# A change to a kernel

A Trainium2 kernel in Tile for eight cores. Each change is traced through the code before it is run; then its result is given, and at the end why.

## The inputs

From the reference program:

~~~python
D_MODEL = 2048
BATCH = 1
SEQ = 1024
DEPTH = 1
MIX_WIDTH = D_MODEL
DA_HEADS = 8
DA_HEAD_DIM = 64
DA_WIDTH = DA_HEADS * 2 * DA_HEAD_DIM
GDN_HEADS = 8
GDN_HEAD_DIM = 128
GDN_WIDTH = GDN_HEADS * GDN_HEAD_DIM
CONV_K = 4
GDN_CHUNK = 64
Q_BLOCK = 128
REL_BUCKETS = 32
REL_MAX_DIST = 128
RMS_EPS = 1e-6
NEG_INF = -1e30
IN_COLS = 4 * DA_WIDTH + 4 * GDN_WIDTH + 2 * GDN_HEADS
kernel_name = "hymba_diffattn_gdn_hybrid"
_drawn_inputs = setup_float32
def setup_float32(seed: int = 0) -> dict:
    key = jax.random.key(0)
    ks = jax.random.split(key, 16)
    f32 = jnp.float32
    x = jax.random.normal(ks[0], (BATCH, SEQ, D_MODEL), f32)
    norm_w = 1.0 + 0.02 * jax.random.normal(ks[1], (DEPTH, D_MODEL), f32)
    w_in = jax.random.normal(ks[2], (DEPTH, D_MODEL, IN_COLS), f32) * (D_MODEL ** -0.5)
    w_out = jax.random.normal(ks[3], (DEPTH, MIX_WIDTH, D_MODEL), f32) * (MIX_WIDTH ** -0.5)
    lambda_q1 = 0.1 * jax.random.normal(ks[4], (DEPTH, DA_HEAD_DIM), f32)
    lambda_k1 = 0.1 * jax.random.normal(ks[5], (DEPTH, DA_HEAD_DIM), f32)
    lambda_q2 = 0.1 * jax.random.normal(ks[6], (DEPTH, DA_HEAD_DIM), f32)
    lambda_k2 = 0.1 * jax.random.normal(ks[7], (DEPTH, DA_HEAD_DIM), f32)
    da_subln_w = 1.0 + 0.02 * jax.random.normal(ks[8], (DEPTH, 2 * DA_HEAD_DIM), f32)
    rel_bias = 0.5 * jax.random.normal(ks[9], (REL_BUCKETS, DA_HEADS), f32)
    conv_w = jax.random.normal(ks[10], (DEPTH, CONV_K, 3 * GDN_WIDTH), f32) * (CONV_K ** -0.5)
    a_log = jnp.log(jax.random.uniform(ks[11], (DEPTH, GDN_HEADS), f32, 1.0, 16.0))
    dt_bias = 0.1 * jax.random.normal(ks[12], (DEPTH, GDN_HEADS), f32)
    gdn_norm_w = 1.0 + 0.02 * jax.random.normal(ks[13], (DEPTH, GDN_HEAD_DIM), f32)
    final_norm_w = 1.0 + 0.02 * jax.random.normal(ks[14], (D_MODEL,), f32)
    return {"x": x, "norm_w": norm_w, "w_in": w_in, "w_out": w_out,
            "lambda_q1": lambda_q1, "lambda_k1": lambda_k1, "lambda_q2": lambda_q2, "lambda_k2": lambda_k2,
            "da_subln_w": da_subln_w, "rel_bias": rel_bias, "conv_w": conv_w, "a_log": a_log,
            "dt_bias": dt_bias, "gdn_norm_w": gdn_norm_w, "final_norm_w": final_norm_w}
def setup_float32(seed=0):
    import zlib
    import numpy as np
    out = dict(_drawn_inputs(seed))
    spreads = {}
    factors = {'norm_w': 3.085,
     'lambda_k1': 5.876,
     'lambda_q2': 6.25,
     'da_subln_w': 8.0,
     'dt_bias': 8.0,
     'gdn_norm_w': 8.0,
     'final_norm_w': 2.785}
    for name, (base, spread) in spreads.items():
        noise = np.random.default_rng([zlib.crc32(name.encode()), seed]).standard_normal(out[name].shape)
        drawn = base * np.exp(spread * noise) if base else spread * noise
        out[name] = __import__('jax').numpy.asarray(drawn.astype(out[name].dtype))
    for name, factor in factors.items():
        out[name] = (out[name] * factor).astype(out[name].dtype)
    return out
def setup_inputs():
    return {k: jnp.asarray(v).astype(jnp.bfloat16) for k, v in setup_float32(0).items()}
~~~

## The kernel

This version passes the check below.

~~~python
import math
import numpy as np
import ml_dtypes
import concourse.bass as bass
import concourse.tile as tile
from concourse import mybir
BF = mybir.dt.bfloat16
F32 = mybir.dt.float32
ALU = mybir.AluOpType
ACT = mybir.ActivationFunctionType
AX = mybir.AxisListType
T = 1024
D = 2048
KT = 16
NB = 8
EPS = 1e-6
LAMBDA_INIT = 0.8 - 0.6 * math.exp(-0.3 * 0)
CORES = ("core_a", "core_b", "hbm")
GROUPS = [list(range(8))]
NXP = 4
PIECES = [(0, 1), (2, 3), (4, 5), (6,), (7,)]
MASKED = -1e30
def input_shard_spec():
    return {
        "w_out": (None, None, CORES),
        "rel_bias": (None, CORES),
        "a_log": (None, CORES),
        "dt_bias": (None, CORES),
        "final_norm_w": (CORES,),
    }
def _bucket(n):
    n = np.maximum(n, 0)
    large = 16 + (np.log(np.maximum(n, 16).astype(np.float32) / np.float32(16)) / np.float32(math.log(128 / 16)) * np.float32(16)).astype(np.int32)
    large = np.minimum(large, 31)
    return np.where(n < 16, n, large)
def _consts():
    p = np.arange(128)
    ident = np.eye(128, dtype=np.float32)
    upper = (p[:, None] <= p[None, :]).astype(np.float32)
    masks = [((p[:, None] // 16 == p[None, :] // 16) & (p[:, None] > p[None, :]))]
    for b in (16, 32, 64):
        masks.append((p[:, None] // (2 * b) == p[None, :] // (2 * b)) & (p[:, None] // b > p[None, :] // b))
    causal = np.where(p[:, None] >= p[None, :], 0.0, MASKED)
    place = np.zeros((128, 2, 192), np.float32)
    place[p, p // 64, 64 + p % 64] = 1.0
    place = place.reshape(128, 384)
    f = np.concatenate([ident, np.ones((128, 128)), upper, causal], axis=1).astype(np.float32)
    b = np.concatenate([ident, np.ones((128, 128)), place, ident[::-1]] + [m for m in masks] + [m.T for m in masks], axis=1).astype(ml_dtypes.bfloat16)
    m = np.arange(1152)
    dist = 1023 - m
    oh = np.zeros((33, 1152), np.float32)
    bk = _bucket(dist)
    ok = dist >= 0
    oh[bk[ok], m[ok]] = 1.0
    oh[32, m[~ok]] = 1.0
    return f, b, oh.astype(ml_dtypes.bfloat16)
def kernel(tc, ins, outs):
    nc = tc.nc
    x = ins["x"][0, :, :]
    w_in = ins["w_in"][0, :, :]
    w_out = ins["w_out"][0, :, :]
    out = outs[0][0, :, :]
    cf_np, cb_np, oh_np = _consts()
    cf_d = nc.inline_tensor(cf_np, name="cf_const")
    cb_d = nc.inline_tensor(cb_np, name="cb_const")
    oh_d = nc.inline_tensor(oh_np, name="oh_const")
    rb_d = nc.dram_tensor("rb_scratch", [1, 1152], BF)
    pid = nc.partition_id()
    import contextlib
    es = contextlib.ExitStack()
    with es:
        const = es.enter_context(tc.sbuf_pool(name="const", bufs=1))
        big = es.enter_context(tc.sbuf_pool(name="big", bufs=1))
        wk = es.enter_context(tc.sbuf_pool(name="wk", bufs=2))
        psum = es.enter_context(tc.psum_pool(name="psum", bufs=2))
        ees = contextlib.ExitStack()
        early = ees.enter_context(tc.sbuf_pool(name="early", bufs=1))
        wv = w_in[:, 0:8192].rearrange("(k p) (s c) -> p k s c", p=128, s=8)
        wg = early.tile([128, KT, 3, 128], BF, name="wg")
        wqk = big.tile([128, KT, 2, 128], BF, name="wqk", tag="wqk")
        wx = big.tile([128, KT, 3, 128], BF, name="wx")
        wab = early.tile([128, KT, 16], BF, name="wab")
        xg0 = [big.tile([128, 8, 4, 64], BF, name=f"xg0{j}", tag=f"xg0{j}") for j in range(NXP)]
        xg1 = [big.tile([128, 8, 8, 64], BF, name=f"xg1{j}") for j in range(2)]
        xo = early.tile([128, D], BF, name="xo")
        xTo = early.tile([128, 2, KT, 64], BF, name="xTo")
        def xsl(kt, h, r0, r1):
            if h:
                return xg1[kt // 8][:, r0:r1, kt % 8, :]
            return xg0[kt // 4][:, r0:r1, kt % 4, :]
        def xrhs(kt, h):
            return xsl(kt, h, 0, 8)
        def wsec(dst, s0, s1, d0, k0, k1):
            for s in range(s0, s1):
                nc.sync.dma_start(out=dst[:, k0:k1, d0 + s - s0, :], in_=wv[:, k0:k1, s, bass.ds(pid * 128, 128)])
        cb = const.tile([128, 11 * 128 + 384], BF, name="cb")
        ident = cb[:, 0:128]
        onesb = cb[:, 128:256]
        place = cb[:, 256:640].rearrange("p (h c) -> p h c", h=2)
        flip = cb[:, 640:768]
        masks = [cb[:, 768 + i * 128:896 + i * 128] for i in range(4)]
        masksT = [cb[:, 1280 + i * 128:1408 + i * 128] for i in range(4)]
        cf = const.tile([128, 512], F32, name="cf")
        identf, onesf, upperf, causal = (cf[:, i * 128:(i + 1) * 128] for i in range(4))
        vrow = const.tile([32, 128], BF, name="vrow")
        nc.vector.memset(vrow[:], 0.0)
        for h in range(2):
            nc.sync.dma_start(out=xo[h * 64:(h + 1) * 64, :], in_=x[bass.ds(pid * 64 + h * 512, 64), :])
        nc.scalar.dma_start(out=cb[:, 0:128], in_=cb_d[:, 0:128])
        nc.scalar.dma_start(out=vrow[0:16, :], in_=ins["norm_w"][0, :].rearrange("(k p) -> k p", p=128))
        wsec(wg, 4, 7, 0, 0, 4)
        nc.scalar.dma_start(out=wab[:], in_=w_in[:, 8192:8208].rearrange("(k p) c -> p k c", p=128))
        nc.scalar.dma_start(out=vrow[16:28, :], in_=ins["conv_w"][0, :, :].rearrange("j (s c) -> (j s) c", c=1024)[:, bass.ds(pid * 128, 128)])
        nc.scalar.dma_start(out=vrow[28:29, :], in_=ins["da_subln_w"][:, :])
        nc.scalar.dma_start(out=vrow[29:30, :], in_=ins["gdn_norm_w"][:, :])
        ad = const.tile([128, 2], BF, name="ad")
        nc.scalar.dma_start(out=ad[:, 0:1], in_=ins["a_log"][:, :].to_broadcast([128, 1]))
        nc.scalar.dma_start(out=ad[:, 1:2], in_=ins["dt_bias"][:, :].to_broadcast([128, 1]))
        neghalf = const.tile([128, 16], F32, name="neghalf")
        nc.gpsimd.memset(neghalf[:], -0.5)
        sqo = big.tile([128, KT, 2, 128], BF, name="sqo", tag="wqk")
        rown = const.tile([128, 4], F32, name="rown")
        nc.scalar.activation(sqo[:, 0:8, :, :].rearrange("p a b c -> p (a b c)"), xo[:], ACT.Square, accum_out=rown[:, 0:1])
        nc.gpsimd.tensor_scalar(rown[:, 1:2], rown[:, 0:1], 1.0 / D, EPS, ALU.mult, ALU.add)
        nc.gpsimd.tensor_tensor(rown[:, 2:3], rown[:, 1:2], neghalf[:, 0:1], ALU.pow)
        wsec(wg, 4, 7, 0, 4, 8)
        nc.sync.dma_start(out=cb[:, 128:640], in_=cb_d[:, 128:640])
        nc.sync.dma_start(out=cf[:, 0:256], in_=cf_d[:, 0:256])
        wsec(wg, 4, 7, 0, 8, 12)
        wsec(wg, 4, 7, 0, 12, 16)
        nc.sync.dma_start(out=cf[:, 256:], in_=cf_d[:, 256:])
        nc.sync.dma_start(out=cb[:, 640:], in_=cb_d[:, 640:])
        lamv = const.tile([128, 4, 64], BF, name="lamv")
        for i, n in enumerate(("lambda_q1", "lambda_k1", "lambda_q2", "lambda_k2")):
            nc.sync.dma_start(out=lamv[:, i, :], in_=ins[n][0:1, :].to_broadcast([128, 64]))
        fw = const.tile([128, 256], BF, name="fw")
        nc.sync.dma_start(out=fw[:], in_=ins["final_norm_w"][:].unsqueeze(0).to_broadcast([128, 256]))
        rbt = const.tile([33, 1], BF, name="rbt")
        nc.vector.memset(rbt[:], MASKED)
        nc.sync.dma_start(out=rbt[0:32, :], in_=ins["rel_bias"][:, :])
        oht = early.tile([33, 1152], BF, name="oht")
        nc.sync.dma_start(out=oht[:], in_=oh_d[:, :])
        pe_order = tc.manual_schedule(engines={mybir.EngineType.PE})
        pe_order.__enter__()
        vt = const.tile([128, 32], F32, name="vt")
        vt_ps = psum.tile([128, 16], BF, name="vt_ps", tag="sc")
        nc.tensor.transpose(vt_ps[:], vrow[0:16, :], ident[0:16, 0:16])
        nc.vector.tensor_copy(vt[:, 0:16], vt_ps[:])
        arecv = const.tile([128, 8, 6], BF, name="arecv")
        asend = const.tile([128, 8, 6], BF, name="asend")
        def own(k0):
            tp = psum.tile([128, 4, 128], BF, name="tpo", tag="sc")
            for k in range(4):
                nc.tensor.transpose(tp[:, k, :], xo[:, (k0 + k) * 128:(k0 + k + 1) * 128], ident)
            nc.vector.tensor_tensor(xTo[:, :, k0:k0 + 4, :], tp[:].rearrange("p k (h t) -> p h k t", h=2), vt[:, k0:k0 + 4].unsqueeze(1).unsqueeze(3).to_broadcast([128, 2, 4, 64]), ALU.mult)
        acc = [[None] * 3, [None] * 3]
        def p1(h, s, kt):
            if kt == 0:
                acc[h][s] = psum.tile([128, 512], F32, name="acc", tag="gd1" if (h, s) in ((0, 2), (1, 1)) else "pj")
            nc.tensor.matmul(acc[h][s][:].rearrange("p (a b) -> p a b", b=64), lhsT=wg[:, kt, s, :], rhs=xrhs(kt, h), start=kt == 0, stop=kt == KT - 1)
        with tc.collective(replica_groups=GROUPS, shared_outs=[t[:] for t in xg0 + xg1] + [arecv[:]], sems=NXP + 3) as cc:
            for j in range(NXP):
                own(4 * j)
                inc = cc.remote_dma_broadcast_einops(xg0[j][:], xTo[:, 0, 4 * j:4 * j + 4, :], remote_sem=cc.sems[j], repeat="R p k t -> S p R k t")
                cc.wait_inc(cc.sems[j], inc, acquire=[xg0[j][:]])
            vt_ps2 = psum.tile([128, 32], BF, name="vt_ps2", tag="sc")
            nc.tensor.transpose(vt_ps2[:], vrow[:], ident[0:32, 0:32])
            nc.vector.tensor_copy(vt[:, 16:32], vt_ps2[:, 16:32])
            nc.vector.tensor_scalar(vt[:, 28:29], vt[:, 28:29], 1.0 - LAMBDA_INIT, None, ALU.mult)
            abo_ps = psum.tile([128, 16], F32, name="abo_ps", tag="gd0")
            for kt in range(KT):
                for h in range(2):
                    nc.tensor.matmul(abo_ps[h * 64:h * 64 + 64, :], lhsT=xTo[:, h, kt, :], rhs=wab[:, kt, :], start=kt == 0, stop=kt == KT - 1)
            abo = const.tile([128, 8, 3], F32, name="abo")
            nc.vector.tensor_scalar(abo[:, :, 0:2], abo_ps[:].rearrange("p (j h) -> p h j", j=2), rown[:, 2:3], None, ALU.mult)
            nc.vector.tensor_copy(abo[:, :, 2:3], rown[:, 2:3].unsqueeze(1).to_broadcast([128, 8, 1]))
            nc.vector.tensor_copy(asend[:, :, 0:3], abo[:])
            nc.vector.tensor_tensor(asend[:, :, 3:6], abo[:], asend[:, :, 0:3], ALU.subtract)
            dgw = [[None] * 4 for _ in range(3)]
            for s in (1, 0, 2):
                for j in range(4):
                    d = early.tile([128, 128], BF, name=f"dgw{s}{j}")
                    nc.vector.tensor_scalar(d[:], ident, vt[:, 16 + 3 * j + s:17 + 3 * j + s], None, ALU.mult)
                    dgw[s][j] = d
            inc = cc.remote_dma_broadcast_einops(arecv[:], asend[:], remote_sem=cc.sems[NXP], rearrange="R p S f -> S p R f")
            cc.wait_inc(cc.sems[NXP], inc, acquire=[arecv[:]])
            for j in range(2):
                inc = cc.remote_dma_broadcast_einops(xg1[j][:], xTo[:, 1, 8 * j:8 * j + 8, :], remote_sem=cc.sems[NXP + 1 + j], repeat="R p k t -> S p R k t")
                cc.wait_inc(cc.sems[NXP + 1 + j], inc, acquire=[xg1[j][:]])
        for w, n in ((wqk, 2), (wx, 3)):
            for i in range(n):
                nc.vector.tensor_copy(w[:, 0, i, 0:1], arecv[:, 0, 0:1])
        wsec(wqk, 0, 2, 0, 0, KT)
        wsec(wx, 2, 4, 0, 0, KT)
        wsec(wx, 7, 8, 2, 0, KT)
        for kt in range(KT - 2):
            for s in range(3):
                p1(0, s, kt)
        rstd_bc = big.tile([128, T], F32, name="rstd_bc")
        def rstd_row(h):
            rb_ps = psum.tile([128, 512], F32, name="rb_ps", tag="gd0")
            for l in range(2):
                dg = early.tile([128, 8, 64], BF, name="dg", bufs=2)
                nc.vector.tensor_tensor(dg[:], place[:, h, 64:128].unsqueeze(1).to_broadcast([128, 8, 64]), arecv[:, :, 2 + 3 * l:3 + 3 * l].to_broadcast([128, 8, 64]), ALU.mult)
                nc.tensor.matmul(rb_ps[:].rearrange("p (r i) -> p r i", r=8), lhsT=onesb, rhs=dg[:], start=l == 0, stop=l == 1)
            nc.scalar.copy(rstd_bc[:, h * 512:(h + 1) * 512], rb_ps[:])
        rstd_row(0)
        sel = psum.tile([128, 2, 4, 6], F32, name="sel", tag="sc")
        for h in range(2):
            nc.tensor.matmul(sel[:, h, :, :], lhsT=place[:, h, 64:192], rhs=arecv[:, 0::2, :], start=True, stop=False)
            nc.tensor.matmul(sel[:, h, :, :], lhsT=place[:, h, 0:128], rhs=arecv[:, 1::2, :], start=False, stop=True)
        abr = const.tile([128, NB, 6], F32, name="abr")
        nc.vector.tensor_copy(abr[:], sel[:].rearrange("p h b f -> p (h b) f"))
        nc.vector.tensor_tensor(abr[:, :, 0:3], abr[:, :, 0:3], abr[:, :, 3:6], ALU.add)
        ab = abr[:, :, 0:2]
        rstd = const.tile([128, NB], F32, name="rstd")
        nc.vector.tensor_copy(rstd[:], abr[:, :, 2])
        pre = [early.tile([128, T + 3], BF, name=f"pre{s}") for s in range(3)]
        for s in range(3):
            nc.gpsimd.memset(pre[s][:, 0:3], 0.0)
        G = [{}, {}]
        def conv(g, fill):
            d = G[g]
            tag = f"gd{g}"
            for s in (1, 0, 2):
                nc.vector.tensor_tensor(pre[s][:, 3 + g * 512:3 + (g + 1) * 512], acc[g][s][:], rstd_bc[:, g * 512:(g + 1) * 512], ALU.mult)
            us = d["us"] = {}
            for s in (1, 0, 2):
                ps = psum.tile([128, 512], F32, name="cv", tag=tag)
                for j in range(4):
                    nc.tensor.matmul(ps[:], lhsT=dgw[s][j][:], rhs=pre[s][:, j + g * 512:j + (g + 1) * 512], start=j == 0, stop=j == 3)
                fill()
                th = early.tile([128, 512], F32, name="cth", bufs=2)
                nc.scalar.activation(th[:], ps[:], ACT.Tanh, scale=0.5)
                u = early.tile([128, 4, 128], BF, name=f"u{s}", bufs=1 if s == 2 else 2)
                nc.vector.scalar_tensor_tensor(u[:].rearrange("p a b -> p (a b)"), th[:], 1.0, ps[:], ALU.add, ALU.mult)
                us[s] = u
        for kt in range(KT - 2, KT):
            for s in range(3):
                p1(0, s, kt)
        for kt in range(8):
            p1(1, 1, kt)
        rest = list(range(8, KT))
        def fill():
            for _ in range(2):
                p1(1, 1, rest.pop(0))
        conv(0, fill)
        while rest:
            fill()
        rstd_row(1)
        pe_order.__exit__(None, None, None)
        ea = const.tile([128, 1], F32, name="ea")
        dtb = const.tile([128, 1], F32, name="dtb")
        nc.vector.tensor_copy(dtb[:], ad[:, 1:2])
        beta = const.tile([128, NB], F32, name="beta")
        sp = const.tile([128, 4, NB], F32, name="sp")
        gdec = const.tile([128, NB], F32, name="gdec")
        nc.scalar.activation(ea[:], ad[:, 0:1], ACT.Exp)
        nc.scalar.activation(beta[:], ab[:, :, 0], ACT.Exp, scale=-1.0)
        nc.vector.tensor_scalar(beta[:], beta[:], 1.0, None, ALU.add)
        nc.vector.reciprocal(beta[:], beta[:])
        nc.vector.tensor_scalar(sp[:, 0, :], ab[:, :, 1], dtb[:], None, ALU.add)
        nc.vector.tensor_scalar(sp[:, 1, :], sp[:, 0, :], 0.0, None, ALU.max)
        nc.scalar.activation(sp[:, 2, :], sp[:, 0, :], ACT.Abs)
        nc.scalar.activation(sp[:, 2, :], sp[:, 2, :], ACT.Exp, scale=-1.0)
        nc.scalar.activation(sp[:, 3, :], sp[:, 2, :], ACT.Ln, bias=1.0)
        nc.vector.tensor_tensor(gdec[:], sp[:, 1, :], sp[:, 3, :], ALU.add)
        nc.vector.tensor_scalar(gdec[:], gdec[:], ea[:], -1.0, ALU.mult, ALU.mult)
        nbeta = const.tile([128, NB], F32, name="nbeta")
        nc.vector.tensor_scalar(nbeta[:], beta[:], -1.0, None, ALU.mult)
        hbeta = const.tile([128, NB], F32, name="hbeta")
        nc.vector.tensor_scalar(hbeta[:], beta[:], 0.5, None, ALU.mult)
        gc_ps = psum.tile([128, NB], F32, name="gc_ps", tag="sc")
        nc.tensor.matmul(gc_ps[:], lhsT=upperf, rhs=gdec[:], start=True, stop=True)
        gcol = const.tile([128, NB], F32, name="gcol")
        nc.vector.tensor_copy(gcol[:], gc_ps[:])
        def bc4(col, n=4):
            return col.unsqueeze(2).to_broadcast([128, n, 128])
        glast = const.tile([128, NB], F32, name="glast")
        Dm, Dn, eG = [], [], []
        for h in range(2):
            hs = slice(h * 4, h * 4 + 4)
            gr_ps = psum.tile([128, 4, 128], F32, name="gr_ps", tag="sc")
            gu = early.tile([128, 4, 128], F32, name="gu", bufs=1)
            nc.vector.tensor_tensor(gu[:], upperf.unsqueeze(1).to_broadcast([128, 4, 128]), bc4(gdec[:, hs]), ALU.mult)
            nc.tensor.matmul(gr_ps[:], lhsT=onesf, rhs=gu[:], start=True, stop=True)
            nc.vector.tensor_copy(glast[:, hs], gr_ps[:, :, 127])
            md = early.tile([128, 4, 128], F32, name="md", bufs=2)
            nc.vector.tensor_tensor(md[:], causal.unsqueeze(1).to_broadcast([128, 4, 128]), gr_ps[:], ALU.subtract)
            Dh = big.tile([128, 4, 128], BF, name=f"Dm{h}")
            Nh = big.tile([128, 4, 128], BF, name=f"Dn{h}")
            eh = big.tile([128, 4, 128], BF, name=f"eG{h}")
            nc.scalar.activation(eh[:], gr_ps[:], ACT.Exp)
            for c in range(4):
                nc.scalar.activation(Dh[:, c, :], md[:, c, :], ACT.Exp, bias=gcol[:, h * 4 + c:h * 4 + c + 1])
            nc.gpsimd.tensor_tensor(Nh[:], Dh[:], bc4(nbeta[:, hs]), ALU.mult)
            Dm.append(Dh)
            Dn.append(Nh)
            eG.append(eh)
        expg = const.tile([128, NB], F32, name="expg")
        egl = const.tile([128, NB], F32, name="egl")
        kdf = const.tile([128, NB], F32, name="kdf")
        bge = const.tile([128, NB], F32, name="bge")
        nc.scalar.activation(expg[:], gcol[:], ACT.Exp)
        nc.scalar.activation(egl[:], glast[:], ACT.Exp)
        nc.vector.tensor_tensor(kdf[:], glast[:], gcol[:], ALU.subtract)
        nc.scalar.activation(kdf[:], kdf[:], ACT.Exp)
        nc.vector.tensor_tensor(bge[:], beta[:], expg[:], ALU.mult)
        def prep(g):
            d = G[g]
            tag = f"gd{g}"
            gs = slice(g * 4, g * 4 + 4)
            us = d["us"]
            st_ps = psum.tile([128, 2, 4], F32, name="st_ps", tag=tag)
            for i, s in enumerate((1, 0)):
                sq = early.tile([128, 4, 128], BF, name="sq")
                nc.scalar.activation(sq[:], us[s][:], ACT.Square)
                for c in range(4):
                    nc.tensor.matmul(st_ps[:, i, c:c + 1], lhsT=sq[:, c, :], rhs=onesb[:, 0:1], start=True, stop=True)
            rqk = const.tile([128, 2, 4], F32, name=f"rqk{g}")
            nc.vector.tensor_scalar(rqk[:, 0, :], st_ps[:, 0, :], 4.0 * EPS, None, ALU.add)
            nc.vector.tensor_scalar(rqk[:, 1, :], st_ps[:, 1, :], 128.0, 512.0 * EPS, ALU.mult, ALU.add)
            for i in range(2):
                nc.gpsimd.tensor_tensor(rqk[:, i, :], rqk[:, i, :], neghalf[:, 0:4], ALU.pow)
            tok = {}
            for nm, s, sc in (("k", 1, rqk[:, 0, :]), ("q", 0, rqk[:, 1, :]), ("v", 2, hbeta[:, gs])):
                tp = psum.tile([128, 4, 128], BF, name="tpk", tag=tag)
                for c in range(4):
                    nc.tensor.transpose(tp[:, c, :], us[s][:, c, :], ident)
                o = big.tile([128, 4, 128], BF, name=f"tok_{nm}{g}")
                nc.vector.tensor_tensor(o[:], tp[:], bc4(sc), ALU.mult)
                tok[nm] = o
                if nm != "v":
                    tp = psum.tile([128, 4, 128], BF, name="tph", tag=tag)
                    for c in range(4):
                        nc.tensor.transpose(tp[:, c, :], o[:, c, :], ident)
                    o2 = big.tile([128, 4, 128], BF, name=f"hT_{nm}{g}")
                    nc.scalar.copy(o2[:], tp[:])
                    tok[nm + "T"] = o2
            d["khT"], d["qhT"], d["vb"] = tok["kT"], tok["qT"], tok["v"]
            d["kbg"] = big.tile([128, 4, 128], BF, name=f"kbg{g}")
            nc.gpsimd.tensor_tensor(d["kbg"][:], tok["k"][:], bc4(bge[:, gs]), ALU.mult)
            d["kdec"] = tok["k"]
            nc.gpsimd.tensor_tensor(tok["k"][:], tok["k"][:], bc4(kdf[:, gs]), ALU.mult)
            d["qgT"] = eG[g]
            nc.gpsimd.tensor_tensor(eG[g][:], tok["qT"][:], eG[g][:], ALU.mult)
        def invert(g):
            d = G[g]
            tag = f"gd{g}"
            khT, qhT, kbg = d["khT"], d["qhT"], d["kbg"]
            YT = d["YT"] = big.tile([128, 4, 128], BF, name=f"YT{g}", tag=f"tok_q{g}")
            nwT = d["nwT"] = big.tile([128, 4, 128], BF, name=f"nwT{g}", tag=f"hT_k{g}")
            qkT = d["qkT"] = big.tile([128, 4, 128], BF, name=f"qkT{g}")
            pool = early if g == 0 else wk
            def gp(dt=F32):
                return psum.tile([128, 4, 128], dt, name="gp", tag=tag)
            def st(nm):
                if nm in ("N1T", "N2T", "N3T"):
                    return pool.tile([128, 4, 128], BF, name=nm, bufs=1)
                return pool.tile([128, 4, 128], BF, name="st", bufs=8)
            def mm4(lhs, rhs, dt=F32):
                ps = gp(dt)
                for c in range(4):
                    nc.tensor.matmul(ps[:, c, :], lhsT=lhs[:, c, :], rhs=rhs[:, c, :], start=True, stop=True)
                return ps
            def tr4(a):
                ps = gp(BF)
                for c in range(4):
                    nc.tensor.transpose(ps[:, c, :], a[:, c, :], ident)
                return ps
            def ev(nm, ps, eng):
                o = st(nm)
                if eng == "a":
                    nc.scalar.copy(o[:], ps[:])
                else:
                    nc.vector.tensor_copy(o[:], ps[:])
                return o
            def evadd(nm, ps, a):
                o = st(nm)
                nc.vector.tensor_tensor(o[:], ps[:], a[:], ALU.add)
                return o
            def mask(nm, a, m, eng):
                o = st(nm)
                eng.tensor_tensor(o[:], a[:], m.unsqueeze(1).to_broadcast([128, 4, 128]), ALU.mult)
                return o
            kk = mm4(khT, khT)
            N = st("N")
            nc.vector.tensor_tensor(N[:], kk[:], Dn[g][:], ALU.mult)
            nt_ps = tr4(N)
            NT = ev("NT", nt_ps, "a")
            N0T = mask("N0T", NT, masksT[0], nc.vector)
            N0 = mask("N0", N, masks[0], nc.vector)
            NlT = [None] + [mask(f"N{l}T", NT, masksT[l], nc.gpsimd) for l in (1, 2, 3)]
            idb = ident.unsqueeze(1).to_broadcast([128, 4, 128])
            Y = st("Y0")
            nc.vector.tensor_tensor(Y[:], N0T[:], idb, ALU.add)
            P, PT = N0, N0T
            for lv in range(3):
                P2 = ev("P", mm4(PT, P), "a")
                if lv < 2:
                    P2T = ev("PT", mm4(P, PT), "v")
                    PT = P2T
                P = P2
                Y = evadd("Y", mm4(P, Y), Y)
            X = ev("X", tr4(Y), "a")
            for l in (1, 2, 3):
                C = ev("C", mm4(NlT[l], X), "a")
                if l < 3:
                    Xn = evadd("Xn", mm4(Y, C), X)
                    Y = evadd("Y", mm4(C, Y), Y)
                    X = Xn
                else:
                    ps = mm4(C, Y)
                    nc.vector.tensor_tensor(YT[:], ps[:], Y[:], ALU.add)
            nc.scalar.mul(nwT[:], mm4(kbg, YT)[:], -1.0)
            qk = mm4(qhT, khT)
            qkm = st("qkm")
            nc.vector.tensor_tensor(qkm[:], qk[:], Dm[g][:], ALU.mult)
            nc.scalar.copy(qkT[:], tr4(qkm)[:])
        state = {}
        oraw = [wk.tile([128, 4, 128], F32, name=f"oraw{h}", bufs=1) for h in range(2)]
        def chain(b):
            d, c = G[b // 4], b % 4
            tag = "gd0"
            S, Sb = state.get("S"), state.get("Sb")
            vn_ps = psum.tile([128, 128], F32, name="vn_ps", tag=tag)
            nc.tensor.matmul(vn_ps[:], lhsT=d["YT"][:, c, :], rhs=d["vb"][:, c, :], start=True, stop=b == 0)
            if b:
                nc.tensor.matmul(vn_ps[:], lhsT=d["nwT"][:, c, :], rhs=Sb[:], start=False, stop=True)
            vn = wk.tile([128, 128], BF, name="vn")
            nc.vector.tensor_copy(vn[:], vn_ps[:])
            if b < NB - 1:
                kv = psum.tile([128, 128], F32, name="kv", tag=tag)
                nc.tensor.matmul(kv[:], lhsT=d["kdec"][:, c, :], rhs=vn[:], start=True, stop=True)
                Sbn = wk.tile([128, 128], BF, name="Sb")
                Sn = wk.tile([128, 128], F32, name="S")
                if b:
                    nc.vector.scalar_tensor_tensor(Sbn[:], S[:], egl[:, b:b + 1], kv[:], ALU.mult, ALU.add)
                    nc.vector.scalar_tensor_tensor(Sn[:], S[:], egl[:, b:b + 1], kv[:], ALU.mult, ALU.add)
                else:
                    nc.vector.tensor_copy(Sbn[:], kv[:])
                    nc.vector.tensor_copy(Sn[:], kv[:])
                state["S"], state["Sb"] = Sn, Sbn
            og_ps = psum.tile([128, 128], F32, name="og_ps", tag=tag)
            if b:
                nc.tensor.matmul(og_ps[:], lhsT=d["qgT"][:, c, :], rhs=Sb[:], start=True, stop=False)
            nc.tensor.matmul(og_ps[:], lhsT=d["qkT"][:, c, :], rhs=vn[:], start=b == 0, stop=True)
            nc.scalar.copy(oraw[b // 4][:, c, :], og_ps[:])
        prep(0)
        invert(0)
        for s in (0, 2):
            for kt in range(KT):
                p1(1, s, kt)
        conv(1, lambda: None)
        prep(1)
        for b in range(4):
            chain(b)
        invert(1)
        lam = const.tile([128, 4], F32, name="lam")
        nc.vector.tensor_copy(lam[:, 0:2], gcol[:, 0:2])
        lj = early.tile([128, 64], F32, name="lj")
        for i in range(2):
            nc.vector.tensor_tensor_reduce(lj[:], lamv[:, 2 * i, :], lamv[:, 2 * i + 1, :], 1.0, 0.0, ALU.mult, ALU.add, lam[:, i:i + 1])
        nc.scalar.activation(lam[:, 0:2], lam[:, 0:2], ACT.Exp)
        nc.vector.tensor_tensor(lam[:, 2:3], lam[:, 1:2], lam[:, 0:1], ALU.subtract)
        nc.vector.tensor_scalar(lam[:, 2:3], lam[:, 2:3], -LAMBDA_INIT, None, ALU.add)
        rbrow = early.tile([1, 1152], BF, name="rbrow")
        for c in range(3):
            rps = psum.tile([1, 384], F32, name="rps", tag="sc")
            nc.tensor.matmul(rps[:], lhsT=rbt[:], rhs=oht[:, c * 384:(c + 1) * 384], start=True, stop=True)
            nc.scalar.copy(rbrow[:, c * 384:(c + 1) * 384], rps[:])
        nc.sync.dma_start(out=rb_d[:, :], in_=rbrow[:])
        biast = big.tile([128, T], BF, name="biast")
        src = rb_d[:, :]
        biasr = early.tile([128, T], BF, name="biasr")
        nc.sync.dma_start(out=biasr[:], in_=bass.AP(src.tensor, 0, [[1, 128], [1, T]]))
        for h in range(2):
            fps = psum.tile([128, 512], F32, name="fps", tag="sc")
            nc.tensor.matmul(fps[:], lhsT=flip, rhs=biasr[:, h * 512:(h + 1) * 512], start=True, stop=True)
            nc.scalar.copy(biast[:, h * 512:(h + 1) * 512], fps[:])
        qT = big.tile([128, T], BF, name="qT")
        kTt = big.tile([128, T], BF, name="kTt")
        def run(gen):
            for _ in gen:
                pass
        def project_qk(h):
            for s, dst in ((0, qT), (1, kTt)):
                ps = psum.tile([128, 512], F32, name="pqk", tag="pj")
                for kt in range(KT):
                    nc.tensor.matmul(ps[:].rearrange("p (a b) -> p a b", b=64), lhsT=wqk[:, kt, s, :], rhs=xrhs(kt, h), start=kt == 0, stop=kt == KT - 1)
                    if kt < KT - 1:
                        yield 0.26
                if s == 0:
                    nc.vector.scalar_tensor_tensor(dst[:, h * 512:(h + 1) * 512], ps[:], 0.125, rstd_bc[:, h * 512:(h + 1) * 512], ALU.mult, ALU.mult)
                else:
                    nc.vector.tensor_tensor(dst[:, h * 512:(h + 1) * 512], ps[:], rstd_bc[:, h * 512:(h + 1) * 512], ALU.mult)
                yield 0.26
        for b in range(4, NB):
            chain(b)
        vda, gz = [None] * 2, [[None] * 2, [None] * 2]
        pending, deferred = [], []
        def v_tokens(h, vT):
            tp = psum.tile([128, 4, 128], BF, name="vtp", tag="pj")
            for c in range(4):
                nc.tensor.transpose(tp[:, c, :], vT[:, c * 128:(c + 1) * 128], ident)
            vda[h] = big.tile([128, 4, 128], BF, name=f"vda{h}")
            nc.vector.tensor_tensor(vda[h][:], tp[:], bc4(rstd[:, h * 4:h * 4 + 4]), ALU.mult)
        def project(h, sections=(0, 1, 2)):
            hs = slice(h * 512, h * 512 + 512)
            vT = None
            for s in sections:
                ps = psum.tile([128, 512], F32, name="pvz", tag="pj")
                for kt in range(KT):
                    nc.tensor.matmul(ps[:].rearrange("p (a b) -> p a b", b=64), lhsT=wx[:, kt, s, :], rhs=xrhs(kt, h), start=kt == 0, stop=kt == KT - 1)
                    if kt < KT - 1:
                        yield 0.26
                    if vT is not None and kt == 3:
                        v_tokens(h, vT)
                        vT = None
                        yield 0.27
                if s == 0:
                    vT = wk.tile([128, 512], BF, name="vT", bufs=1)
                    nc.scalar.copy(vT[:], ps[:])
                    if s == sections[-1]:
                        pending.append((h, vT))
                else:
                    xh = wk.tile([128, 512], F32, name="xh", bufs=1)
                    nc.vector.scalar_tensor_tensor(xh[:], ps[:], 0.5, rstd_bc[:, hs], ALU.mult, ALU.mult)
                    th = wk.tile([128, 512], F32, name="th", bufs=1)
                    nc.scalar.activation(th[:], xh[:], ACT.Tanh)
                    gz[s - 1][h] = big.tile([128, 512], BF, name=f"gz{s}{h}")
                    g = gz[s - 1][h]
                    if h == 0:
                        nc.vector.scalar_tensor_tensor(g[:], th[:], 1.0, xh[:], ALU.add, ALU.mult)
                    else:
                        deferred.append(lambda g=g, th=th, xh=xh: nc.vector.scalar_tensor_tensor(g[:], th[:], 1.0, xh[:], ALU.add, ALU.mult))
                yield 0.26
        gdn_ogs = [None] * 2
        def gdn_norm(h):
            s1 = wk.tile([128, 8], F32, name="gdn_s")
            jk = wk.tile([128, 128], BF, name="jk")
            for c in range(4):
                nc.scalar.activation(jk[:], oraw[h][:, c, :], ACT.Square, accum_out=s1[:, c:c + 1])
            nc.gpsimd.tensor_scalar(s1[:, 0:4], s1[:, 0:4], 1.0 / 128, EPS, ALU.mult, ALU.add)
            nc.gpsimd.tensor_tensor(s1[:, 4:8], s1[:, 0:4], neghalf[:, 0:4], ALU.pow)
            ogs = wk.tile([128, 4, 128], BF, name=f"gdn_ogs{h}", bufs=1)
            for c in range(4):
                nc.scalar.activation(ogs[:, c, :], oraw[h][:, c, :], ACT.Copy, scale=s1[:, 4 + c:5 + c])
            gdn_ogs[h] = ogs
        def gdn_out(h):
            ogs = gdn_ogs[h]
            tp = psum.tile([128, 4, 128], BF, name="gtp", tag="gd0")
            for c in range(4):
                nc.tensor.transpose(tp[:, c, :], ogs[:, c, :], ident)
            mine = late.tile([128, 512], BF, name="mineg", bufs=1)
            nc.vector.scalar_tensor_tensor(mine[:], tp[:].rearrange("p c t -> p (c t)"), vt[:, 29:30], gz[1][h][:], ALU.mult, ALU.mult)
            return mine
        st = [{} for _ in range(NB)]
        def a_scores(b, m):
            n = (b + 1) * 128
            d = st[b].setdefault(m, {})
            sb = d["sb"] = wk.tile([128, T], F32, name="sb")
            mx = d["mx"] = wk.tile([128, 4], F32, name="mx", bufs=4)
            pieces = [(c0, min(c0 + 512, n)) for c0 in range(0, n, 512)]
            d["last"] = len(pieces) - 1
            for pi, (c0, c1) in enumerate(pieces):
                sps = psum.tile([128, 512], F32, name="sps", tag="gd0" if m else "sc")
                nc.tensor.matmul(sps[:, 0:c1 - c0], lhsT=qT[m * 64:(m + 1) * 64, b * 128:(b + 1) * 128], rhs=kTt[m * 64:(m + 1) * 64, c0:c1], start=True, stop=True)
                off = T - n
                nc.vector.tensor_tensor_reduce(sb[:, c0:c1], sps[:, 0:c1 - c0], biast[:, off + c0:off + c1], -1.0, 3e38 if pi == 0 else mx[:, 0:1], ALU.add, ALU.min, mx[:, pi:pi + 1])
        def a_exp(b, m):
            n = (b + 1) * 128
            d = st[b][m]
            mx, last = d["mx"], d["last"]
            pt = d["pt"] = late.tile([128, T], BF, name=f"pt{m}")
            nc.scalar.activation(pt[:, 0:n], d["sb"][:, 0:n], ACT.Exp, scale=-1.0, bias=mx[:, last:last + 1], accum_out=mx[:, 2:3])
        def a_dg(b, m):
            d = st[b][m]
            mx = d["mx"]
            nc.vector.reciprocal(mx[:, 3:4], mx[:, 2:3])
            dgb = d["dg"] = wk.tile([128, 128], BF, name=f"dgb{m}")
            if m == 0:
                nc.vector.tensor_scalar(dgb[:], ident, mx[:, 3:4], None, ALU.mult)
            else:
                nc.vector.tensor_scalar(dgb[:], ident, mx[:, 3:4], lam[:, 2:3], ALU.mult, ALU.mult)
        def a_ap(b):
            at = st[b]["at"] = late.tile([128, T], BF, name="at", bufs=1)
            for c0 in range(0, b + 1, 4):
                c1 = min(c0 + 4, b + 1)
                aps = psum.tile([128, 512], F32, name="aps", tag="gd1")
                for c in range(c0, c1):
                    for m in range(2):
                        nc.tensor.matmul(aps[:, (c - c0) * 128:(c - c0 + 1) * 128], lhsT=st[b][m]["pt"][:, c * 128:(c + 1) * 128], rhs=st[b][m]["dg"][:], start=m == 0, stop=m == 1)
                nc.scalar.copy(at[:, c0 * 128:c1 * 128], aps[:, 0:(c1 - c0) * 128])
        def a_av(b):
            at = st[b]["at"]
            o_ps = psum.tile([128, 128], F32, name="o_ps", tag="gd1")
            for c in range(b + 1):
                nc.tensor.matmul(o_ps[:], lhsT=at[:, c * 128:(c + 1) * 128], rhs=vda[c // 4][:, c % 4, :], start=c == 0, stop=c == b)
            oda = st[b]["oda"] = wk.tile([128, 128], F32, name="oda")
            s1 = st[b]["s1"] = wk.tile([128, 4], F32, name="eps_s")
            jk = wk.tile([128, 128], BF, name="jk")
            nc.scalar.copy(oda[:], o_ps[:])
            nc.scalar.activation(jk[:], oda[:], ACT.Square, accum_out=s1[:, 0:1])
            nc.gpsimd.tensor_scalar(s1[:, 0:1], s1[:, 0:1], 1.0 / 128, EPS, ALU.mult, ALU.add)
            nc.gpsimd.tensor_tensor(s1[:, 1:2], s1[:, 0:1], neghalf[:, 0:1], ALU.pow)
        def a_ogs(b):
            ogs = st[b]["ogs"] = wk.tile([128, 128], BF, name="ogs")
            nc.scalar.activation(ogs[:], st[b]["oda"][:], ACT.Copy, scale=st[b]["s1"][:, 1:2])
        run(project_qk(0))
        run(project(0))
        gdn_norm(0)
        gdn_norm(1)
        ees.close()
        late = es.enter_context(tc.sbuf_pool(name="late", bufs=2, reuse_waits="tile"))
        gathg = [late.tile([128, 8, 512], BF, name=f"gathg{i}", bufs=1) for i in range(2)]
        gathd = [big.tile([128, 8, 256], BF, name=f"gathd{i}", tag=f"xg0{i + 2}") if i < 2 else late.tile([128, 8, len(p) * 128], BF, name=f"gathd{i}", bufs=1) for i, p in enumerate(PIECES)]
        yall = [late.tile([128, 8, len(p) * 258], BF, name=f"yall{i}", bufs=1) for i, p in enumerate(PIECES)]
        xv = x.rearrange("(b p) d -> p b d", p=128)
        ET = mybir.EngineType
        order = tc.manual_schedule(engines={ET.PE, ET.DVE, ET.Activation, ET.Pool})
        with tc.collective(replica_groups=GROUPS, shared_outs=[t[:] for t in gathg + gathd + yall], sems=2 + 2 * len(PIECES)) as cc:
            order.__enter__()
            nsem = [0]
            wo = []
            xres = late.tile([128, NB, 256], BF, name="xres", bufs=1)
            nc.sync.dma_start(out=xres[:], in_=xv[:, :, bass.ds(pid * 256, 256)])
            for j in range(2):
                wo.append(big.tile([128, 8, 2, 128], BF, name=f"wo{j}", tag=f"xg0{j}"))
                nc.sync.dma_start(out=wo[j][:].rearrange("p k a c -> p k (a c)"), in_=w_out[j * 1024:(j + 1) * 1024, :].rearrange("(k p) c -> p k c", p=128))
            def send(dst, src, pat):
                sem = cc.sems[nsem[0]]
                nsem[0] += 1
                inc = cc.remote_dma_broadcast_einops(dst, src, remote_sem=sem, repeat=pat)
                cc.wait_inc(sem, inc, acquire=[dst])
            def outproj(i):
                blocks = PIECES[i]
                ysend = late.tile([128, 2 * 258], BF, name="ysend")
                n = len(blocks)
                yf = late.tile([128, 2], F32, name="yf")
                for bb, blk in enumerate(blocks):
                    ops = psum.tile([128, 256], F32, name="ops", tag="pj")
                    nc.tensor.matmul(ops[:], lhsT=ident, rhs=xres[:, blk, :], start=True, stop=False)
                    yield 0.13
                    parts = [(gathg[blk // 4], (blk % 4) * 128, 1), (gathd[i], bb * 128, 0)]
                    if i == 2:
                        parts.reverse()
                    for pi, (src, c0, j) in enumerate(parts):
                        for r_ in range(8):
                            nc.tensor.matmul(ops[:], lhsT=src[:, r_, c0:c0 + 128], rhs=wo[j][:, r_, :, :].rearrange("p a c -> p (a c)"), start=False, stop=pi == 1 and r_ == 7)
                            if r_ < 7 or pi == 0:
                                yield 0.13
                    yj = wk.tile([128, 256], BF, name="yj")
                    nc.scalar.activation(yj[:], ops[:], ACT.Square, accum_out=yf[:, bb:bb + 1])
                    nc.vector.tensor_tensor(ysend[:, bb * 256:(bb + 1) * 256], ops[:], fw[:], ALU.mult)
                    if bb < n - 1:
                        yield 0.13
                yl = ysend[:, n * 256:]
                nc.vector.tensor_copy(yl[:, 0:n], yf[:, 0:n])
                nc.vector.tensor_tensor(yl[:, n:2 * n], yf[:, 0:n], yl[:, 0:n], ALU.subtract)
                send(yall[i][:], ysend[:, 0:n * 258], "R p f -> S p R f")
                yield 0.13
            def finish(i):
                blocks = PIECES[i]
                n = len(blocks)
                fs = wk.tile([128, 2, 2], F32, name="fs")
                for bb in range(n):
                    nc.vector.tensor_reduce(fs[:, 0, bb:bb + 1], yall[i][:, :, n * 256 + bb::n], axis=AX.XY, op=ALU.add)
                nc.vector.tensor_scalar(fs[:, 0, 0:n], fs[:, 0, 0:n], 1.0 / D, EPS, ALU.mult, ALU.add)
                nc.gpsimd.tensor_tensor(fs[:, 1, 0:n], fs[:, 0, 0:n], neghalf[:, 0:n], ALU.pow)
                for bb, blk in enumerate(blocks):
                    ot = yall[i][:, :, bb * 256:(bb + 1) * 256]
                    nc.vector.tensor_scalar(ot, ot, fs[:, 1, bb:bb + 1], None, ALU.mult)
                    nc.sync.dma_start(out=out[blk * 128:(blk + 1) * 128, :].rearrange("p (r c) -> p r c", r=8), in_=ot)
            where = {b: (i, p.index(b)) for i, p in enumerate(PIECES) for b in p}
            mines = {}
            def a_tp(b):
                i, off = where[b]
                if off == 0:
                    mines[i] = late.tile([128, 256], BF, name="mine")
                tp = psum.tile([128, 128], BF, name="otp", tag="gd0")
                nc.tensor.transpose(tp[:], st[b]["ogs"][:], ident)
                nc.vector.scalar_tensor_tensor(mines[i][:, off * 128:off * 128 + 128], tp[:], vt[:, 28:29], gz[0][b // 4][:, (b % 4) * 128:(b % 4 + 1) * 128], ALU.mult, ALU.mult)
                if b == PIECES[i][-1]:
                    send(gathd[i][:], mines[i][:, 0:len(PIECES[i]) * 128], "R p f -> S p R f")
            queue = []
            def fill(us):
                while queue and us > 0.05:
                    c = next(queue[0], None)
                    if c is None:
                        queue.pop(0)
                    else:
                        us -= c
            def drain():
                fill(1e9)
            def defer():
                while deferred:
                    deferred.pop(0)()
            def gdn_send():
                defer()
                send(gathg[1][:], gdn_out(1)[:], "R p f -> S p R f")
                yield 0.26
            def slot(b, fa, fb, fc, fd, post=()):
                more = b + 1 < NB
                if b > 0:
                    a_ogs(b - 1)
                if more:
                    for m in range(2):
                        a_scores(b + 1, m)
                    a_exp(b + 1, 0)
                defer()
                fill(fa)
                if b > 0:
                    a_tp(b - 1)
                fill(fb)
                a_ap(b)
                if more:
                    a_exp(b + 1, 1)
                    a_dg(b + 1, 0)
                fill(fc)
                a_av(b)
                if more:
                    a_dg(b + 1, 1)
                for p in post:
                    p()
                fill(fd)
            for m in range(2):
                a_scores(0, m)
                a_exp(0, m)
                a_dg(0, m)
            queue += [project_qk(1), project(1, (0, 1)), outproj(0), project(1, (2,)), gdn_send(), outproj(1)]
            slot(0, 0.5, 0.8, 1.0, 0.8)
            send(gathg[0][:], gdn_out(0)[:], "R p f -> S p R f")
            slot(1, 0.5, 1.0, 1.0, 0.8)
            slot(2, 0.5, 1.2, 1.0, 0.8)
            slot(3, 1.0, 1.0, 1.2, 0.8)
            slot(4, 1.0, 0.8, 1.2, 0.8)
            slot(5, 1.0, 0.8, 1.2, 0.8)
            slot(6, 1.0, 0.8, 1.2, 0.8, post=[lambda: finish(0)])
            slot(7, 1.0, 0.8, 1.2, 0.3)
            a_ogs(7)
            fill(1.7)
            a_tp(7)
            drain()
            run(outproj(2))
            finish(1)
            run(outproj(3))
            run(outproj(4))
            for i in range(2, 5):
                finish(i)
            order.__exit__(None, None, None)
~~~

## The check

Each version is built for the chip and then run in the instruction-level simulator with its race detector on. The run must end, and the outputs must be finite and agree with the reference within bounds. A version can fail by a data race, a semaphore race, a deadlock, NaN or inf, wrong values, a read of memory that it has not written, or a refusal by the build. The simulator fills memory that was never written with NaN and refuses most reads of bytes that still belong to an earlier tile. Tile gives a tile its slot at its first write; tiles of one tag take their slots in the order in which the code first writes them, while other ready work may be reordered; a deadlock over slots is found when the kernel is built. The race detector takes semaphore waits and drains, with what follows from them, as order. Queue order serves between TensorE's matmuls and transposes, except in the row-tile case below; on another engine it does not order a compute instruction's write after an earlier compute instruction's read, whatever the distance. It also counts as data races, when nothing orders them, two engines on one PSUM bank and 32-partition quadrant, reads included; two matmuls from different row tiles of one tiling mode into one bank and quadrant; and two Pool instructions in which different Q7 cores both read or both write the same 16 partitions, the cores being counted from each operand's start partition. A wait on an engine's compute instruction covers its earlier compute instructions. Most reads of SBUF or PSUM bytes last written under another tensor's name are refused, padding included.

## Change 1, to the kernel above

~~~diff
--- before.py
+++ after.py
@@ -500,7 +500,7 @@
         vda, gz = [None] * 2, [[None] * 2, [None] * 2]
         pending, deferred = [], []
         def v_tokens(h, vT):
-            tp = psum.tile([128, 4, 128], BF, name="vtp", tag="pj")
+            tp = psum.tile([128, 4, 128], BF, name="vtp", tag="gd1" if h else "pj")
             for c in range(4):
                 nc.tensor.transpose(tp[:, c, :], vT[:, c * 128:(c + 1) * 128], ident)
             vda[h] = big.tile([128, 4, 128], BF, name=f"vda{h}")
@@ -633,33 +633,36 @@
                 nsem[0] += 1
                 inc = cc.remote_dma_broadcast_einops(dst, src, remote_sem=sem, repeat=pat)
                 cc.wait_inc(sem, inc, acquire=[dst])
-            def outproj(i):
+            ops = {}
+            def part(i, which, tag, start):
+                for bb, blk in enumerate(PIECES[i]):
+                    if start:
+                        ops[blk] = psum.tile([128, 256], F32, name="ops", tag=tag)
+                        nc.tensor.matmul(ops[blk][:], lhsT=ident, rhs=xres[:, blk, :], start=True, stop=False)
+                        yield 0.13
+                    src, c0 = (gathg[blk // 4], (blk % 4) * 128) if which else (gathd[i], bb * 128)
+                    for r_ in range(8):
+                        nc.tensor.matmul(ops[blk][:], lhsT=src[:, r_, c0:c0 + 128], rhs=wo[which][:, r_, :, :].rearrange("p a c -> p (a c)"), start=False, stop=not start and r_ == 7)
+                        yield 0.13
+            def outproj(i, tag="pj"):
+                first = 1 if i < 2 else 0
+                yield from part(i, first, tag, True)
+                yield from project_out(i, 1 - first)
+            def project_out(i, which):
                 blocks = PIECES[i]
+                yield from part(i, which, None, False)
                 ysend = late.tile([128, 2 * 258], BF, name="ysend")
                 n = len(blocks)
                 yf = late.tile([128, 2], F32, name="yf")
                 for bb, blk in enumerate(blocks):
-                    ops = psum.tile([128, 256], F32, name="ops", tag="pj")
-                    nc.tensor.matmul(ops[:], lhsT=ident, rhs=xres[:, blk, :], start=True, stop=False)
-                    yield 0.13
-                    parts = [(gathg[blk // 4], (blk % 4) * 128, 1), (gathd[i], bb * 128, 0)]
-                    if i == 2:
-                        parts.reverse()
-                    for pi, (src, c0, j) in enumerate(parts):
-                        for r_ in range(8):
-                            nc.tensor.matmul(ops[:], lhsT=src[:, r_, c0:c0 + 128], rhs=wo[j][:, r_, :, :].rearrange("p a c -> p (a c)"), start=False, stop=pi == 1 and r_ == 7)
-                            if r_ < 7 or pi == 0:
-                                yield 0.13
                     yj = wk.tile([128, 256], BF, name="yj")
-                    nc.scalar.activation(yj[:], ops[:], ACT.Square, accum_out=yf[:, bb:bb + 1])
-                    nc.vector.tensor_tensor(ysend[:, bb * 256:(bb + 1) * 256], ops[:], fw[:], ALU.mult)
-                    if bb < n - 1:
-                        yield 0.13
+                    nc.scalar.activation(yj[:], ops[blk][:], ACT.Square, accum_out=yf[:, bb:bb + 1])
+                    nc.vector.tensor_tensor(ysend[:, bb * 256:(bb + 1) * 256], ops[blk][:], fw[:], ALU.mult)
                 yl = ysend[:, n * 256:]
                 nc.vector.tensor_copy(yl[:, 0:n], yf[:, 0:n])
                 nc.vector.tensor_tensor(yl[:, n:2 * n], yf[:, 0:n], yl[:, 0:n], ALU.subtract)
                 send(yall[i][:], ysend[:, 0:n * 258], "R p f -> S p R f")
-                yield 0.13
+                yield 0.0
             def finish(i):
                 blocks = PIECES[i]
                 n = len(blocks)
@@ -700,7 +703,7 @@
                 defer()
                 send(gathg[1][:], gdn_out(1)[:], "R p f -> S p R f")
                 yield 0.26
-            def slot(b, fa, fb, fc, fd, post=()):
+            def slot(b, fa, fb, fc, fd, tps=None, mid=()):
                 more = b + 1 < NB
                 if b > 0:
                     a_ogs(b - 1)
@@ -710,10 +713,14 @@
                     a_exp(b + 1, 0)
                 defer()
                 fill(fa)
-                if b > 0:
-                    a_tp(b - 1)
+                if pending:
+                    v_tokens(*pending.pop())
+                for t in ([b - 1] if b > 0 else []) if tps is None else tps:
+                    a_tp(t)
                 fill(fb)
                 a_ap(b)
+                for p in mid:
+                    p()
                 if more:
                     a_exp(b + 1, 1)
                     a_dg(b + 1, 0)
@@ -721,31 +728,37 @@
                 a_av(b)
                 if more:
                     a_dg(b + 1, 1)
-                for p in post:
-                    p()
                 fill(fd)
             for m in range(2):
                 a_scores(0, m)
                 a_exp(0, m)
                 a_dg(0, m)
-            queue += [project_qk(1), project(1, (0, 1)), outproj(0), project(1, (2,)), gdn_send(), outproj(1)]
+            queue += [project_qk(1), project(1, (0,)), outproj(0)]
             slot(0, 0.5, 0.8, 1.0, 0.8)
             send(gathg[0][:], gdn_out(0)[:], "R p f -> S p R f")
             slot(1, 0.5, 1.0, 1.0, 0.8)
             slot(2, 0.5, 1.2, 1.0, 0.8)
-            slot(3, 1.0, 1.0, 1.2, 0.8)
+            slot(3, 1.0, 1.0, 1.2, 0.9)
             slot(4, 1.0, 0.8, 1.2, 0.8)
-            slot(5, 1.0, 0.8, 1.2, 0.8)
-            slot(6, 1.0, 0.8, 1.2, 0.8, post=[lambda: finish(0)])
-            slot(7, 1.0, 0.8, 1.2, 0.3)
+            drain()
+            queue += [project(1, (1,)), outproj(1)]
+            slot(5, 1.0, 0.8, 1.2, 1.1, tps=[])
+            slot(6, 1.0, 0.8, 1.2, 0.8, tps=[4, 5], mid=[lambda: finish(0)])
+            drain()
+            queue.append(project(1, (2,)))
+            slot(7, 1.0, 0.8, 1.2, 5.0)
             a_ogs(7)
-            fill(1.7)
+            drain()
+            defer()
             a_tp(7)
-            drain()
-            run(outproj(2))
+            send(gathg[1][:], gdn_out(1)[:], "R p f -> S p R f")
+            run(part(2, 0, "pj", True))
             finish(1)
-            run(outproj(3))
-            run(outproj(4))
+            run(part(3, 0, "sc", True))
+            run(project_out(2, 1))
+            run(project_out(3, 1))
+            run(part(4, 1, "sc", True))
+            run(project_out(4, 0))
             for i in range(2, 5):
                 finish(i)
             order.__exit__(None, None, None)
~~~

### Trace

1. Hunks in order.
 - `v_tokens`: tag of `vtp` becomes "gd1" for h=1.
 - `outproj` is split into `part` (matmuls into `ops[blk]`, tags pj or sc) and `project_out` (second half, evacuation, `send`). The last yield becomes 0.0.
 - `slot`: `post` goes; `tps` and `mid` come; `pending` is drained after `fill(fa)`.
 - Schedule: the queue is cut into `project(1,(0,))`, `(1,)` and `(2,)`; `a_tp(4)` moves to slot 6; `finish(0)` moves to the middle of slot 6; `gathg[1]` is sent after `a_tp(7)`; the tail interleaves pieces 2 and 3.

2. Is `vda[1]` written before `a_av(4)` reads it? `project(1,(0,))` ends with `pending.append((h, vT))`, so the fill counts decide.
 - A 0.26 step gives fill(0.5)=2, fill(0.8)=3, fill(1.0)=4 and fill(1.2)=5 steps. Slot 0 takes 12, slot 1 takes 13 and slot 2 takes 14, a total of 39.
 - `project_qk(1)` has 32 steps, done within `fb` of slot 2 (25+2+5=32). `a_scores(4)` in slot 3 therefore follows both evacuations.
 - `project(1,(0,))` is steps 33 to 48. Slot 3 reaches 43 and 47, and step 48 falls in `fill(fc)`.
 - The `pending` test of slot 3 came earlier and found an empty list. Slot 4 runs `v_tokens(1, vT)` after `fill(fa)`, before `a_av(4)`.
 - The h=0 call has `sections[-1]` = 2, so nothing stale enters `pending`.

 `vda[1]` is written in time.

3. Can `vtp` on gd1 jam? [128,4,128] BF is 1024 bytes, one bank.
 - The gd1 users of this phase are `aps` (read by ACT) and `o_ps` (read by ACT). Each is consumed before the next but one is requested, and `vtp` is read at once by the DVE multiply.
 - In slot 4 `outproj(0)` may hold `ops[0]` and `ops[1]`, both pj slots, at exactly that moment. The old tag would have blocked there; gd1 does not.
 - VectorE reads PSUM and writes `vda1` in SBUF, which is legal.

4. Does `outproj(0)` read written data? Its first step runs in `fc` of slot 3.
 - It takes `part(0, 1, "pj", True)`, so `gathg[0]` with c0 = 0 and 128, and `wo[1]`. `send(gathg[0]...)` is traced after slot 0.
 - The second half takes `gathd[0]` and `wo[0]`; that send is in `a_tp(1)`, slot 2.
 - Pairing: the old list had gathg with j=1 and gathd with j=0; `wo[which]` gives the same.
 - Steps: 2×9+16=34 of 0.13. Slot 3 does 7+7, and slot 4 has room for 29 against the 20 left, so the evacuation falls in slot 4 and `drain()` closes the generator.

5. Are two open accumulation groups safe? `ops[0]` and `ops[1]` are separate tiles, so separate pj banks. The Trainium skill's PSUM page says that a starting matmul clears bits over its own bank only, so the second identity matmul leaves the first sum alone. `stop=not start and r_ == 7` closes each group in its second pass. Evacuation by ACT and DVE from one bank is ordered by Tile's tracking of a tile's bank.

6. Does pj ever need a third live slot?
 - Slot 3: `pvz` of section 0 is released by `nc.scalar.copy(vT[:], ps[:])`, which waits for nothing later.
 - Slot 5: `pvz` of section 1 is released by the `xh` multiply; then `ops[2]` and `ops[3]`.
 - After slot 6, `drain()` evacuates both before `project(1,(2,))` is queued.
 - Tail: `ops[4]` and `ops[5]` take pj, while `ops[6]` and `ops[7]` take sc, whose last `sps` were already reduced by DVE. No sc or pj tile is requested between opening and evacuation beyond these.

 The slots suffice.

7. Is `gz[0][1]` ready for `a_tp(4)`? It is a deferred lambda appended at step 16 of `project(1,(1,))`.
 - Slot 5 gives 4+3+5=12 steps, then `fill(1.1)`: four steps leave 0.06, above 0.05, so the generator is popped and `outproj(1)` gives one 0.13 step. All 16 steps are done.
 - Slot 6 calls `defer()` before `tps=[4, 5]`.
 - The one-buffer `xh` and `th` are next written by section 2 in slot 7, after the deferred reader in code, and for `xh` in DVE order too.

 The margin is one step, but it is fixed arithmetic rather than timing.

8. Does delaying `a_tp(4)` overrun `ogs`? The wk pool has two buffers. `a_ogs(4)` in slot 5 and `a_ogs(5)` in slot 6 fill them; both transposes follow in slot 6, and `a_ogs(6)` comes in slot 7. In `a_tp(4)`, off is 0, so `mines[2]` is made; `a_tp(5)` fills columns 128 to 255 and sends 256. Slot 7 has the default list [6], and `a_tp(7)` is explicit. Each block is transposed once.

9. `outproj(1)`: `gathg[0]` and `gathd[1]`, the latter sent by `a_tp(3)` in slot 4. Slot 6 does 8+6+9+6=29 after the one step of slot 5, 30 of 34; `drain()` completes it. `yield 0.0` returns a number, not None, so `fill` does not pop early and simply goes on. `finish(0)` in slot 6 reads `yall[0]`, sent in slot 4; its waits concern only earlier sends on every core.

10. `project(1,(2,))` needs 16 steps. Slot 7 starts them, and `fill(5.0)` or the `drain()` after it completes them. `defer()` then writes `gz[1][1]`, which `gdn_out(1)` reads after `a_tp(7)`. `gdn_send` is defined but no longer queued, so `gathg[1]` is sent once.

11. Semaphores: sends are gathg 2, gathd 5 and yall 5, twelve in all, against `sems=2 + 2 * len(PIECES)` = 12. The index advances once per send in an order common to all cores. Is a cross-core cycle possible? Each wait needs only sends that precede its readers in the common program order, so none forms.

12. Tail by data: `part(2,0)` reads `gathd[2]`, sent in slot 6; `part(3,0)` reads `gathd[3]`, sent by `a_tp(6)`; `project_out(2,1)` and `(3,1)` read `gathg[1]` at columns 0, 128 and 256; `part(4,1)` reads 384; `project_out(4,0)` reads `gathd[4]`, sent by `a_tp(7)`. `finish(1)` follows the send of `yall[1]`; finishes 2 to 4 come last. `ysend` and `yf` keep two buffers, each `ysend` released by its send. `project_out` gets tag None only with start False, where no tile is made.

13. Weighing: no fault was found. The riskiest new access is `a_tp(4)`'s read of `gz[0][1]`, closed by the sixteenth step inside `fill(1.1)` and `defer()` at the head of slot 6. Next is `vda[1]`, closed by `if pending:` in slot 4. The pj pressure is met by the gd1 and sc tags. The forecast is a pass.

Verdict before the run: it passes the check (chance of passing: 88 in 100).

### Result

The version passed the check.

## Why change 1 passed

A near version deadlocked:

~~~text
concourse.bass_interp.DeadlockException: Deadlock detected!
Tile vtp_1623 (needed by I-1624, InstMatmult from kernel.py::505) is waiting for a slot of tag 'pj' of pool 'psum' (bufs=2); all of that tag's slots are held by ops_1564, ops_1589.
If the tiles on a line above must be live at the same time, raise bufs= for their tag or give some of them another tag.
Core 0, ins I-1625, InstMatmult from kernel.py::505 deadlocked waiting for instruction I-1624, InstMatmult from kernel.py::505 to start in instruction I-1625
Core 0, ins I-1626, InstMatmult from kernel.py::505 deadlocked waiting for instruction I-1625, InstMatmult from kernel.py::505 to start in instruction I-1626
[cut]
~~~

From that version to this one:

~~~diff
--- before.py
+++ after.py
@@ -501,5 +501,5 @@
         pending, deferred = [], []
         def v_tokens(h, vT):
-            tp = psum.tile([128, 4, 128], BF, name="vtp", tag="pj")
+            tp = psum.tile([128, 4, 128], BF, name="vtp", tag="gd1" if h else "pj")
             for c in range(4):
                 nc.tensor.transpose(tp[:, c, :], vT[:, c * 128:(c + 1) * 128], ident)
~~~

The place most likely to break is `v_tokens(1, vT)` in slot 4. By then `outproj(0)` has run 7+7 steps in slot 3 and 8 in slot 4's `fill(fa)`. That is 22 of its 34 matmul steps, so `ops[0]` and `ops[1]` are both open and hold both "pj" slots (bufs=2). They are freed only after the rest of their second-half matmuls, which come later in the manual PE order.

The line that keeps it right is `tag="gd1" if h else "pj"`. The earlier gd1 tiles, `aps` and `o_ps`, are evacuated by ACT copies that need no later PE work, so a slot comes free.

The near version differs only in this tag. Its message says `vtp_1623` waits for a slot of 'pj', "held by ops_1564, ops_1589". The transposes wait for a slot that only later PE instructions can release. The rule, that a tile waits for a slot of its tag while the PE order is fixed, comes from the code and the message. Tile found this while building, so no program reached a chip.

In the kernel before the change, `vtp` also used "pj". There `v_tokens` ran inside `project(1, (0, 1))` at `kt == 3` of section 1, when only that section's `pvz` was open, and `outproj(0)` stood later in the queue.

The trace in hindsight. The forecast was right. One clause proves false, without effect on the verdict: step 4 says that `drain()` closes the generator of `outproj(0)`. In slot 4 `fill(fa)` and `fill(fb)` run 8 and 6 steps, up to 28 of 34. `fill(fc)` runs the last six with 0.42 left, so the evacuation, the send and the pop also fall there, and the `drain()` after slot 4 finds an empty queue. Step 3 decided it: "The old tag would have blocked there; gd1 does not" is what the near run shows. Its "may hold" is settled as does hold: 22 steps run, the second tile opened at step 10. Recounted and confirmed: 39 steps through slot 2, step 48 in `fill(fc)` of slot 3, the 16 steps of `project(1, (1,))` in slot 5, 30 of the 34 steps of `outproj(1)` before the `drain()` that follows slot 6, and twelve sends on twelve semaphores. The pass settles, for the check, the slot doubts of step 6 and the cross-core doubt of step 11. No step rested on left-out lines.

To carry over. When a change keeps accumulators open across interleaved work under a fixed PE order, list every tile of their tag that is requested before their evacuation. If the open tiles already fill that tag's bufs, something must change: for example, the new tile or some of the open ones get another tag, the tag more bufs, or the request a place before they are opened or after their evacuation.
